# A change to a kernel

A Trainium2 kernel in raw Bass. Each change is traced through the code before it is run; then its result is given, and at the end why.

## The inputs

From the reference program:

~~~python
D_MODEL = 1024
BATCH = 1
SEQ = 256
DEPTH = 1
DEC_BATCH = 8
DEC_SEQ = 8
PAST_LEN = 1024
PAGE_SIZE = 128
HEAD_DIM = 64
N_HEADS = D_MODEL // HEAD_DIM
A_HEADS = N_HEADS // 2
B_HEADS = N_HEADS - A_HEADS
B_KV_HEADS = 2
B_GROUP = B_HEADS // B_KV_HEADS
A_PATTERNS = ((128, 1), (512, 4), (2048, 16))
A_BUF_MAX = 2048
CMP_LEN = 32
CMP_STRIDE = 16
CMP_HID = 256
SEL_BLOCK = 64
SEL_TOPN = 16
WIN = 512
BAND_BLOCK = 128
SEL_QBLOCK = 16
ROPE_THETA = 500000.0
ROT_DIM = HEAD_DIM // 4
ATTN_SCALE = HEAD_DIM ** -0.5
PEER_HEADS = 8
PEER_KEYS = 128
PEER_EXPERTS = PEER_KEYS * PEER_KEYS
PEER_DK = 256
PEER_TOPK = 16
PEER_CHUNK = 256
LN_EPS = 1e-5
DN_ALPHA = (2 * DEPTH) ** 0.25
DN_BETA = (8 * DEPTH) ** -0.25
PROJ_SIZES = (A_HEADS * HEAD_DIM,) * 3 + (B_HEADS * HEAD_DIM,) + (B_KV_HEADS * HEAD_DIM,) * 6 + (3 * B_HEADS,)
PROJ_DIM = sum(PROJ_SIZES)
kernel_name = 'hymba_longnet_nsa_peer'
~~~

The reference program's inputs, by name, type and shape:

~~~text
x_prompt: float32 [1, 256, 1024]
x_sample: float32 [8, 8, 1024]
cache_a_k: float32 [1, 8, 1024, 8, 64]
cache_a_v: float32 [1, 8, 1024, 8, 64]
cache_cmp_k: float32 [1, 80, 128, 2, 64]
cache_cmp_v: float32 [1, 80, 128, 2, 64]
cache_sel_k: float32 [1, 80, 128, 2, 64]
cache_sel_v: float32 [1, 80, 128, 2, 64]
cache_win_k: float32 [1, 8, 512, 2, 64]
cache_win_v: float32 [1, 8, 512, 2, 64]
page_table: int32 [8, 8]
w_in: float32 [1, 1024, 2840]
w_o: float32 [1, 1024, 1024]
cmp_pe_k: float32 [1, 32, 64]
cmp_w1_k: float32 [1, 2048, 256]
cmp_w2_k: float32 [1, 256, 64]
cmp_pe_v: float32 [1, 32, 64]
cmp_w1_v: float32 [1, 2048, 256]
cmp_w2_v: float32 [1, 256, 64]
ln1_g: float32 [1, 1024]
ln1_b: float32 [1, 1024]
ln2_g: float32 [1, 1024]
ln2_b: float32 [1, 1024]
peer_wq: float32 [1, 1024, 2048]
peer_k1: float32 [1, 8, 128, 128]
peer_k2: float32 [1, 8, 128, 128]
peer_u: float32 [1, 16384, 1024]
peer_v: float32 [1, 16384, 1024]
~~~

## The kernel

This version passes the check below. Parts that the changes do not touch are left out, as marked.

~~~python
from contextlib import ExitStack
import numpy as np
import concourse.bass as bass
from concourse import mybir
F32 = mybir.dt.float32
F32R = mybir.dt.float32r
BF16 = mybir.dt.bfloat16
I32 = mybir.dt.int32
U32 = mybir.dt.uint32
ALU = mybir.AluOpType
ACT = mybir.ActivationFunctionType
AX = mybir.AxisListType
class Names:
    pass
P = 128
D = 1024
KD = D // P
SEQ = 256
NB = 8
NT = 8
ROWS = SEQ + NB * NT
TILES = 3
RT = [P, P, NB * NT]
PAST = 1024
# ... lines 25 to 30 left out
ROT = HD // 4
HALF = ROT // 2
# ... lines 33 to 54 left out
def project_block(nc, d, t, s):
    with ExitStack() as ctx:
        sb = lambda n, sh, dt=F32: ctx.enter_context(nc.sbuf_tensor(n, sh, dt))
        xT = t.big[:, 0:KD * ROWS].rearrange("p (k n) -> p k n", k=KD)
# ... lines 59 to 155 left out
        def _(act):
            def evac(n):
                if n:
                    act.wait_ge(s["evac"], 3 * n)
                for i in range(TILES):
# ... lines 161 to 168 left out
                    src = ps[3 * (n % 2) + i]
# ... lines 170 to 193 left out
        def _(ve):
            cos = lambda i: c0[:, P + HALF * i:P + HALF * (i + 1)]
            sin = lambda i: c0[:, P + HALF * (TILES + i):P + HALF * (TILES + i + 1)]
            def split(u):
                n, x = steps[u]
                c = 2 * WCOLS[n]
                ve.wait_ge(s["w_hi"], u + 1)
                if n == 0:
                    k = slice(2 * x, 2 * x + 2)
                    ve.tensor_tensor(xh[:, k, ROWS:HWC], xT[:, k, SEQ:ROWS], xh[:, k, SEQ:ROWS].bitcast(F32), ALU.subtract)
                    ve.tensor_tensor(xl[:, k], xT[:, k, 0:SEQ], xh[:, k, 0:SEQ].bitcast(F32), ALU.subtract)
                if u >= 2:
                    ve.wait_ge(s["w_used"], u - 1)
                ve.tensor_tensor(wl[:, u % 2, 0:c], w[u % 3][:, 0:c], wh[:, u % 2, 0:c].bitcast(F32), ALU.subtract).then_inc(s["w_lo"], 1)
# ... lines 208 to 218 left out
            def turn_rope(i):
# ... lines 220 to 224 left out
                x1, x2 = z[:, :, 0:HALF], z[:, :, HALF:ROT]
# ... lines 226 to 270 left out
def keep_copy(gp, d, s, c):
    b, x = c // 10, c % 10
    r = slice(32 * (x % 4), 32 * (x % 4 + 1))
    if x < 4:
        dst, src = d.keep_ak[b, r], d.a_k[b, r, :, NT:PAST]
    elif x < 8:
        r = slice(r.start, min(r.stop, P - 1))
        dst, src = d.keep_av[b, r], d.a_v[b, r.start + 1:r.stop + 1]
    elif x == 8:
        dst, src = d.keep_wk[b], d.w_k[b, :, NT:512]
    else:
        dst, src = d.keep_wv[b], d.w_v[b, 2:P]
    gp.dma_start(dst, src).then_inc(s["kept"], 16)
def load_cmp_pages(eng, t, d, s, slot, first, places=range(PAGES)):
# ... lines 285 to 288 left out
def compress_block(nc, d, t, s):
    with ExitStack() as ctx:
        sb = lambda n, sh, dt=F32: ctx.enter_context(nc.sbuf_tensor(n, sh, dt))
# ... lines 292 to 311 left out
        def _(pe):
            pe.wait_ge(s["w1"], 64)
            def hidden(u):
                b, a = units[u]
                pe.wait_ge(s[f"cmp_pg{b % 2}"], 16 * PAGES * (b // 2 + 1))
                if u >= 2:
                    pe.wait_ge(s["cmp_gelu"], 2 * (u - 1))
                pages_n = PAGES if b else PAGES + 3
                n = 8 * pages_n
                for h in range(2):
                    for c in range(CMP_W1):
                        rhs = pages[:, b % 2, 0:pages_n, a, :, c % 8, :].rearrange("p g k b -> p k g b")
                        o = ph[u % 2][:, h, :, 1:1 + n] if c < 8 else ph[u % 2][:, h, :, 0:n]
                        mm = pe.matmul(o.rearrange("p k (g b) -> p k g b", b=8), w1[a][:, c, h * P:(h + 1) * P], rhs,
                                       start=(c == 0), stop=(c == CMP_W1 - 1), skip_group_check=True)
                mm.then_inc(s["cmp_hid"], 1)
# ... lines 328 to 398 left out
NSEL = 17
def attention_block(nc, d, t, s, front):
    with ExitStack() as ctx:
        sb = lambda n, sh, dt=F32: ctx.enter_context(nc.sbuf_tensor(n, sh, dt))
# ... lines 403 to 429 left out
        x1 = wk[0:64, 512:512 + NB * NSEL]
# ... lines 431 to 438 left out
        bank = lambda i: t.psum[:, i]
        KINDS = ["A", "cmp", "sel", "win"]
        units = [(i, c, k) for i in range(2) for c in range(4) for k in KINDS]
        NU = len(units)
# ... lines 443 to 638 left out
        def _(act):
# ... lines 640 to 646 left out
            def p_out(u):
# ... lines 648 to 651 left out
                src = bank(4 + u % 2)[0:kr, :].rearrange("p (e x q) -> p e x q", e=2, x=2)[:, :, 0:nk, :]
# ... lines 653 to 717 left out
        def _(ve):
# ... lines 719 to 795 left out
            ve.tensor_copy(x1[:], bank(2)[0:64, 0:NB * NSEL]).then_inc(s["i_pc"], 1)
            ve.wait_ge(s["i_mm"], 4)
            ve.tensor_scalar(imp[:], bank(7)[0:64, 0:NB * NSEL].rearrange("p (b j) -> p b j", j=NSEL)[:, :, 14:0:-1], -1.0, None, ALU.mult).then_inc(s["i_sel"], 1)
# ... lines 799 to 807 left out
            ve.tensor_tensor(pen[:, :, 1:15], ca[0:64, CA_RV:CA_RV + 14].unsqueeze(1).broadcast_to([64, NB, 14]),
                             tif[:].unsqueeze(2).broadcast_to([64, NB, 14]), ALU.is_equal).then_inc(s["i_sel"], 1)
            ve.wait_ge(s["i_sel"], 3 + 2 * NB)
            ve.tensor_scalar(pen[:, :, 1:15], pen[:, :, 1:15], NEG, None, ALU.mult).then_inc(s["i_pen"], 1)
# ... lines 812 to 816 left out
            def negmax(b, n):
# ... lines 818 to 820 left out
                ve.tensor_reduce(z, v, AX.X, ALU.max, negate=True).then_inc(s["s_max"], 1)
            def normed(b):
# ... lines 823 to 827 left out
                ve.tensor_tensor(stB[:, b, :, 3], stB[:, b, :, 2], gs[:, b, 1:3], ALU.mult).then_inc(s["s_fac"], 1)
# ... lines 829 to 833 left out
                ve.tensor_scalar(z, o[0:64, P:2 * P], gs[:, b, 0:1], None, ALU.mult).then_inc(s["s_branch"], 1)
                ve.tensor_scalar(oA[:, q, :], o[:, 0:P], stA[:, b, 2:3], None, ALU.mult)
                ve.wait_ge(s["s_branch"], 2 * b + 1)
                ve.scalar_tensor_tensor(z, o[0:64, 2 * P:3 * P], stB[:, b, 0, 3:4], z, ALU.mult, ALU.add).then_inc(s["s_branch"], 1)
                ve.wait_ge(s["s_branch"], 2 * b + 2)
                ve.scalar_tensor_tensor(z, o[0:64, 3 * P:4 * P], stB[:, b, 1, 3:4], z, ALU.mult, ALU.add).then_inc(s["s_normed"], 1)
# ... lines 840 to 867 left out
TOPK = 16
PAIRS = [TOPK // (a + 1) for a in range(8)]
POFF = [sum(PAIRS[:a]) for a in range(9)]
NPAIR = POFF[8] + 8
HU = 2 * NH + NH // 2
LOW = -3e38
class Norm:
    def __init__(self, s, first, x, psum, y, lnp, bn, mv):
        self.s, self.first, self.x, self.psum, self.y, self.lnp, self.bn, self.mv = s, first, x, psum, y, lnp, bn, mv
    def moments(self, ve, i):
        s, T, r = self.s, self.first + i, RT[i]
        x, y, bn, mv = self.x(i), self.y(i), self.bn, self.mv
        for h in range(2):
            c = slice(512 * h, 512 * (h + 1))
            ve.scalar_tensor_tensor(y[:, c], x[:, c], ALPHA, self.psum(i, h), ALU.mult, ALU.add).then_inc(s["ln_sum"], 1)
# ... lines 883 to 890 left out
        ve.tensor_scalar(mv[0:r, i, 2:3], mv[0:r, i, 1:2], EPS, None, ALU.add).then_inc(s["ln_var"], 1)
# ... lines 892 to 895 left out
    def factors(self, ve, i):
# ... lines 897 to 900 left out
        ve.scalar_tensor_tensor(mv[:, 3:4], mv[:, 0:1], -1.0, mv[:, 2:3], ALU.mult, ALU.mult).then_inc(s["ln_fac"], 1)
# ... lines 902 to 905 left out
    def gain(self, eng, i, h):
        s, T, r, c = self.s, self.first + i, RT[i], slice(512 * h, 512 * (h + 1))
        mid, end = [("ln_lg", "ln_l"), ("ln_rg", "ln_r")][h]
        y = self.y(i)[:, c]
        eng.wait_ge(s["ln_scaled"], T + 1)
        if T and h:
            eng.wait_ge(s[end], T)
# ... lines 913 to 918 stand in the diff
        wo = t.big[:].rearrange("p (k n) -> p k n", k=KD)
        xr = sb("x_rows", [P, TILES, D])
        ln = sb("ln1", [P, 2, D])
# ... lines 922 to 928 stand in the diff
        ix = sb("top_idx", [P, 2, 4, TOPK], U32)
        ixf = sb("top_idxf", [P, 2, 4, TOPK])
        i128 = sb("top_idx128", [P, 2, 2, TOPK])
        cv = sb("pair_vals", [P, 2, NPAIR])
        cv2 = sb("pair_vals2", [P, 2, NPAIR])
        ci = sb("pair_ids", [P, 2, 2, NPAIR])
# ... lines 935 to 941 stand in the diff
        den = sb("gate_sum", [P, 2, HU])
        cT = sb("ids_turned", [P, ROWS])
        gT = sb("gates_turned", [P, ROWS])
# ... lines 945 to 949 left out
        OT, x1, ident = t.OT, t.x1, t.c0[:, 0:P]
        bank = lambda i: t.psum[:, i]
        norm = Norm(s, 0, lambda i: xr[0:RT[i], i, :], lambda i, h: bank(2 * i + h)[0:RT[i], :], lambda i: x1[0:RT[i], i, :], ln, bn, mv)
# ... lines 953 to 958 stand in the diff
                sp.dma_start(xr[0:RT[i], i, :], d.x_rows[P * i:P * i + RT[i], :]).then_inc(s["ld_xr"], 16)
# ... lines 960 to 962 left out
            sp.dma_start(ky[:], d.peer_keys).then_inc(s["ld_ky"], 16)
# ... lines 964 to 981 stand in the diff
                    for k in range(KD):
# ... lines 983 to 986 left out
                mm.then_inc(s["o_mm"], 1)
# ... lines 988 to 998 left out
            for g in range(4):
# ... lines 1000 to 1007 left out
                for i, l in by_group[g]:
# ... lines 1009 to 1011 left out
                    for j in range(4):
                        for r0, q in ([(0, 4 * l + j)] if i < 2 else [(0, 4 * l + j), (64, 4 * l + 8 + j)]):
# ... lines 1014 to 1019 stand in the diff
                h = slice(8 * i, min(8 * i + 8, HU))
                n = 16 * (h.stop - h.start)
                pe.transpose(bank(4 + i)[0:n, 0:P], ids[:, h].rearrange("p h k -> p (h k)"), ident)
                pe.transpose(bank(4 + i)[0:n, P:2 * P], bv[:, h].rearrange("p h k -> p (h k)"), ident).then_inc(s["id_turn"], 1)
        @block.scalar
        def _(act):
# ... lines 1026 to 1028 left out
            for x in range(2 * TILES):
                i, c = x // 2, 4 * (x % 2)
                act.wait_ge(s["x_turn"], x + 1)
                act.activation(xT[:, c:c + 4, P * i:P * i + RT[i]], bank(6 + x % 2).rearrange("p (c q) -> p c q", q=P)[:, :, 0:RT[i]],
                               ACT.Copy).then_inc(s["x_out"], 1)
            act.wait_ge(s["x_out"], 6)
            for g in range(4):
                for j in range(4 * g, 4 * g + 4):
                    act.wait_ge(s["q_mm"], j + 1)
                    act.activation(qT[:, j, :], bank(j % 2)[:, 0:ROWS], ACT.Copy).then_inc(s["q_out"], 1)
                for x in by_group[g]:
                    u = units.index(x)
                    act.wait_ge(s["sc_mm"], u + 1)
# ... lines 1042 to 1049 stand in the diff
        def _(gp):
            gp.wait_ge(s["ld_xr"], 80)
            for i in range(TILES):
                norm.gain(gp, i, 1)
            gp.wait_ge(s["ln_r"], TILES)
            for u in range(len(units)):
# ... lines 1056 to 1067 left out
                if u >= 2:
                    gp.wait_ge(s["id_mul"], u - 1)
                gp.tensor_scalar(i128[:, q], z[:, :, 0, :], float(P), None, ALU.mult).then_inc(s["pr128"], 1)
# ... lines 1071 to 1074 left out
                gp.tensor_tensor(ci[:, q, :, POFF[8]:NPAIR], i128[:, q, :, 8:16], z[:, :, 1, 0].unsqueeze(2).broadcast_to([P, 2, 8]), ALU.add)\
                  .then_inc(s["pair"], 1)
                gp.wait_ge(s["pair"], u + 1)
# ... lines 1078 to 1084 stand in the diff
        @block.vector
        def _(ve):
            ve.wait_ge(s["ld_ky"], 32)
            ve.tensor_copy(iop[:], io[:].unsqueeze(2).broadcast_to([P, NPAIR, TOPK])).then_inc(s["g_den"], 1)
            ve.wait_ge(s["g_den"], 1)
            ve.wait_ge(s["ld_xr"], 80)
            for i in range(TILES):
                r = RT[i]
                ve.wait_ge(s["o_mm"], i + 1)
# ... lines 1094 to 1096 left out
            def top16(n, base, src, src2, vals, idxs, names):
                a, b, c = names
                for j in range(n):
                    ve.max(vals(j)[:, 0:8], src(j)).then_inc(s[a], 1)
                ve.wait_ge(s[a], base + n)
                for j in range(n):
                    ve.max_index(idxs(j)[:, 0:8], vals(j)[:, 0:8], src(j))
                    ve.match_replace(src2(j), vals(j)[:, 0:8], src(j), LOW).then_inc(s[b], 1)
# ... lines 1105 to 1107 left out
                ve.wait_ge(s[a + "b"], base + n)
                for j in range(n):
# ... lines 1110 to 1116 stand in the diff
                if u >= 2:
                    ve.wait_ge(s["pair_v"], u - 1)
# ... lines 1119 to 1132 left out
                if u >= 2:
                    ve.wait_ge(s["id_mul"], u - 1)
                ve.tensor_tensor(eq[:, q], iop[:].unsqueeze(1).broadcast_to([P, 2, NPAIR, TOPK]),
                                 bf[:].unsqueeze(2).broadcast_to([P, 2, NPAIR, TOPK]), ALU.is_equal).then_inc(s["id_eq"], 1)
# ... lines 1137 to 1141 left out
            ve.tensor_reduce(den[:, 0], bv[:], AX.X, ALU.add).then_inc(s["g_den"], 1)
# ... lines 1143 to 1145 left out
            ve.tensor_tensor(bv[:], bv[:], over(den[:, 0]), ALU.mult).then_inc(s["g_fin"], 1)
# ... lines 1147 to 1159 left out
            def after(ins):
                step[0] += 1
                ins.then_inc(s["split"], 1)
                ve.wait_ge(s["split"], step[0])
# ... lines 1164 to 1175 left out
NE = 128
GT = 8
GRP = 64
HWC = TILES * P
assert ROWS + RT[2] == HWC
# ... lines 1181 to 1186 stand in the diff
        sb = lambda n, sh, dt=F32: ctx.enter_context(nc.sbuf_tensor(n, sh, dt))
        W = sb("gate_matrix", [P, 2, NE, GRP])
        Wt = sb("gate_tile", [P, 2, P])
        us = t.big[:, 0:2 * D].rearrange("p (s n) -> p s n", s=2)
# ... lines 1191 to 1205 stand in the diff
        Z = sb("sample_weights", [P, 2, 2, 32])
        bn = sb("ln2_bn", [P, 12])
        mv = sb("ln2_mv", [P, TILES, 4])
        block = ctx.enter_context(nc.Block())
        bank = lambda i: t.psum[:, i]
        slot = lambda q: t.psum[:, 2 * q:2 * q + 2].rearrange("p b n -> p (b n)")
        YS, ST, H = bank(4), bank(5), bank(6)
        x1 = lambda i: t.x1[0:RT[i], i, :]
        ident = t.c0[:, 0:P]
        ysl = gr[0:64, 0, 0:512]
        sums = lambda i, h: bank(2 * i + h) if i < 2 else (YS[0:64, :], ysl)[h]
# ... lines 1217 to 1252 stand in the diff
                    sp.wait_ge(s[done], TILES + i + 1)
                    sp.dma_start(d.o_y[P * i:P * i + RT[i], c], x1(i)[:, c]).then_inc(s["st_y"], 16)
            sp.wait_ge(s["st_y"], 96)
        @block.tensor
        def _(pe):
            pe.sem_inc(s["c_mm"], 2)
            pe.sem_inc(s["y_mm"], 1)
            def product1(n, q):
                pe.wait_ge(s["u_lo"], n + 1)
                pe.wait_ge(s["gelu"], n)
                for k in range(KD):
                    kc = slice(k * P, (k + 1) * P)
                    pe.matmul(H[:, 0:SEQ], uh[:, q, kc], x1h[:, k, :], start=(k == 0), stop=False)
# ... lines 1266 to 1274 stand in the diff
                        for h in range(2):
                            mm = pe.matmul(bank(2 * i + h), a[:, q, r], b[:, q, 512 * h:512 * (h + 1)], start=False,
                                           stop=stop and x == 2, skip_group_check=True)
                    if stop:
                        mm.then_inc(s["y_done"], 1)
                if not stop:
                    mm.then_inc(s["y_mm"], 1)
            def gate_rows(c, q):
                out = slot(q)
                pe.wait_ge(s["onehot"], c + 1)
                pe.wait_ge(s["W_out"], c + 1)
                for r in range(GT):
                    mm = pe.matmul(out[:, r * NE:(r + 1) * NE], A[:, q, r, :], E[:, q, r, :], start=True, stop=True)
                mm.then_inc(s["c_mm"], 1)
            def sample_values(b):
                pe.wait_ge(s["v_gates"], b + 1)
                for x in range(UN):
                    pe.wait_ge(s[f"ld_g{x}"], b * 16 + 16 * 17)
                for e in range(2):
                    for g in range(2):
                        for h in range(2):
                            o = 64 * h + 32 * g
                            mm = pe.matmul(YS[o:o + 32, :], Z[:, e, g, :], gr[:, 2 * e + g, 512 * h:512 * (h + 1)], start=False, stop=False,
# ... lines 1298 to 1307 stand in the diff
                        pe.matmul(H[:, 0:SEQ], uh[:, 0, kc], x1h[:, k, :], start=(k == 0), stop=False)
                        pe.matmul(H[:, 0:SEQ], uh[:, 0, kc], x1l[:, k, :], start=False, stop=False)
# ... lines 1310 to 1395 stand in the diff
            def onehots(c, q):
                ve.wait_ge(s["c_mm"], c + 1)
                ve.tensor_tensor(E[:, q], iof.unsqueeze(1).broadcast_to([P, GT, NE]),
                                 t.i2[:, bass.ds(c * GT, GT)].unsqueeze(2).broadcast_to([P, GT, NE]), ALU.is_equal)
                for r in range(GT):
                    one = bass.ds(c * GT + r, 1)
                    ins = ve.tensor_scalar(A[:, q, r], iof, t.i1[:, one], t.gt[:, one], ALU.is_equal, ALU.mult)
                ins.then_inc(s["onehot"], 1)
# ... lines 1404 to 1438 stand in the diff
                    ve.tensor_tensor(hs[:], hs[:], t.sg[:], ALU.mult).then_inc(s["n_gate"], 1)
# ... lines 1440 to 1450 stand in the diff
            for i in range(2):
                ve.wait_ge(s["y_done"], i + 1)
# ... lines 1453 to 1462 left out
        def _(gp):
            def gather_u(m):
                gp.indirect_dma_start(gr[:, m % UN, :], None, d.peer_u_rows, bass.IndirectOffsetOnAxis(t.uix[:, m:m + 1], 0))\
                  .then_inc(s[f"ld_g{m % UN}"], 16)
            def gather_v(b, x):
                r = 32 * (x % 2) + 2 * b + x // 2
                gp.indirect_dma_start(gr[:, x, :], None, d.peer_v.rearrange("a p n -> (a p) n"), bass.IndirectOffsetOnAxis(t.vix[:, r:r + 1], 0))\
                  .then_inc(s[f"ld_g{x}"], 16)
# ... lines 1471 to 1476 stand in the diff
            for b in range(16):
                for x in range(UN):
                    if b:
                        gp.wait_ge(s["v_mm"], b)
                    else:
                        gp.wait_ge(s["dots"], 60 + x + 1)
                    gather_v(b, x)
                if b:
                    for e in range(2):
                        ins = gp.memset(Z[:, e, :, 2 * b - 2 + e], 0.0)
                    ins.then_inc(s["v_clear"], 1)
                else:
                    gp.wait_ge(s["n_turned"], 2)
                gp.wait_ge(s["v_clear"], b + 1)
                for e in range(2):
                    ins = gp.tensor_copy(Z[:, e, :, 2 * b + e], sT[:, 2 * b + e:NS:32])
                ins.then_inc(s["v_gates"], 1)
# ... lines 1494 to 1528 left out
def layouts(x):
# ... lines 1530 to 1536 left out
    qa, ka, va, qb, kc, vc, ks, vs, kw, vw, gl = [w[:, cut[i]:cut[i + 1]] for i in range(11)]
# ... lines 1538 to 1573 left out
s_sel_used s_branch s_normed s_out_turned s_OT i_pc i_mm i_dve i_sel i_pen ld_wo0 ld_wo1 ld_xr ld_ky ld_wq0 ld_wq1 ld_wq2
ld_wq3 o_mm x_turn x_out x_hi x_lo q_mm q_out sc_mm sc_out ln_sum ln_st ln_mean ln_var ln_root ln_fac ln_scaled ln_lg
# ... lines 1576 to 1582 stand in the diff
        s = {n: ctx.enter_context(nc.semaphore(n)) for n in SEMS}
        t = Names()
        t.psum = ctx.enter_context(nc.psum_tensor("psum", [P, 8, 512], F32))
        t.c0 = sb("c0", [P, C0_W])
        t.OT = sb("OT", [P, KD, ROWS])
        t.big = sb("big", [P, KD * D])
# ... lines 1589 to 1598 left out
        with ExitStack() as c1:
            front = {n: c1.enter_context(nc.semaphore(n)) for n in FRONT_SEMS}
# ... lines 1601 to 1609 left out
        attention_block(nc, d, t, s, front)
# ... lines 1611 to 1616 stand in the diff
        t.gt = sb("gates_of", [P, SEQ])
# ... lines 1618 to 1622 left out
def kernel(**inputs):
# ... lines 1624 to 1628 left out
    for n, v in arrays.items():
        d.__dict__[n] = nc.dram_tensor("in_" + n, v.shape, mybir.dt.from_np(v.dtype), kind="ExternalInput").ap()
    for n, shape in OUTS.items():
# ... lines 1632 to 1637 stand in the diff
    new = lambda a: a[SEQ:].reshape(1, NB, NT, -1, HD)
    old = lambda a: a[:SEQ].reshape(1, 1, SEQ, -1, HD)
    kc, vc, vs, vw = [o["o_kv"][:, P * i:P * (i + 1)] for i in range(4)]
# ... lines 1641 to 1651 left out
~~~

## The check

Each version is built for the chip and then run in the instruction-level simulator with its race detector on. The run must end, and the outputs must be finite and agree with the reference within bounds. A version can fail by a data race, a semaphore race, a deadlock, NaN or inf, wrong values, a read of memory that it has not written, or a refusal by the build. The simulator fills memory that was never written with NaN and refuses most reads of bytes that still belong to an earlier tile.

## Change 1, to the kernel above

~~~diff
--- before.py
+++ after.py
@@ -913,6 +913,20 @@
         eng.tensor_tensor(y, y, self.lnp[0:r, 0, c], ALU.mult).then_inc(s[mid], 1)
         eng.wait_ge(s[mid], T + 1)
         eng.tensor_tensor(y, y, self.lnp[0:r, 1, c], ALU.add).then_inc(s[end], 1)
+EARLY, EARLY_R = 32, 16
+def early_hidden(pe, t, s, n, m, u):
+    if not isinstance(n, int) or n >= 2:
+        pe.wait_ge(s["hp_out"], n - 1)
+    for k in range(KD):
+        mm = pe.matmul(t.psum[:, 7, SEQ * m:SEQ * (m + 1)], u[:, k * P:(k + 1) * P], t.xT[:, k, 0:SEQ], start=(k == 0), stop=(k == KD - 1))
+    mm.then_inc(s["hp_mm"], 1)
+def early_out(act, d, t, s, n, m, stored=None):
+    act.wait_ge(s["hp_mm"], n + 1)
+    if stored is not None or n >= 2:
+        act.wait_ge(s[f"st_h{m}"], 16 * (n // 2) if stored is None else stored)
+    act.activation(t.hp[:, m], t.psum[:, 7, SEQ * m:SEQ * (m + 1)], ACT.Copy).then_inc(s["hp_out"], 1)
+    act.wait_ge(s["hp_out"], n + 1)
+    act.dma_start(d.early[bass.ds(n, 1)].rearrange("a p r -> p (a r)"), t.hp[:, m]).then_inc(s[f"st_h{m}"], 16)
 def route_block(nc, d, t, s):
     with ExitStack() as ctx:
         sb = lambda n, sh, dt=F32: ctx.enter_context(nc.sbuf_tensor(n, sh, dt))
@@ -922,7 +936,7 @@
         wq = sb("wq_ring", [P, 4, KD, P])
         ky = sb("peer_keys", [P, HH, P])
         qT = sb("peer_q", [P, HH, ROWS])
-        xT = sb("x1T", [P, KD, ROWS])
+        xT = t.xT
         sc = sb("peer_scores", [P, 3, 4, P])
         sc2 = sb("peer_scores2", [P, 4, P])
         v = sb("top_vals", [P, 2, 4, TOPK])
@@ -935,7 +949,7 @@
         bi = sb("best_idx", [P, 2, TOPK], U32)
         bf = sb("best_idxf", [P, 2, TOPK], BF16)
         eq = sb("best_onehot", [P, 2, 2, NPAIR, TOPK], BF16)
-        pi = sb("onehot_ids", [P, 2, 2, NPAIR, TOPK])
+        pi = sb("onehot_ids", [P, 2, 2, TOPK, NPAIR])
         iop = sb("iota_wide", [P, NPAIR, TOPK], BF16)
         bv = sb("best_vals", [P, HU, TOPK])
         ids = sb("expert_ids", [P, HU, TOPK])
@@ -953,6 +967,9 @@
         by_group = [[(0, 0), (1, 0)], [(0, 1), (1, 1)], [(0, 2), (1, 2), (2, 0)], [(0, 3), (1, 3), (2, 1)]]
         units = [x for g in by_group for x in g]
         head = lambda u: 8 * units[u][0] + 2 * units[u][1]
+        after_unit = {4: 0, 5: 1, 6: 2}
+        def load_early(sp, n):
+            sp.dma_start(t.big[:, n % 4 * D:(n % 4 + 1) * D], d.peer_u[4 * n]).then_inc(s[f"ld_p{n % 4}"], 16)
         @block.sync
         def _(sp):
             for i in range(TILES):
@@ -964,18 +981,25 @@
             for j in range(HH):
                 if j >= 4:
                     sp.wait_ge(s["q_mm"], j - 3)
+                if j == 8:
+                    sp.wait_ge(s["o_mm"], TILES)
+                    for n in range(4):
+                        load_early(sp, n)
                 sp.dma_start(wq[:, j % 4], d.peer_wq[j]).then_inc(s[f"ld_wq{j % 4}"], 16)
             sp.wait_ge(s["ln_l"], TILES)
             sp.wait_ge(s["ln_r"], TILES)
             sp.dma_start(t.x1[64:P, 2, :], t.x1[0:64, 2, :]).then_inc(s["x1_twice"], 16)
-            for m in range(2):
-                sp.dma_start(t.big[:, m * D:(m + 1) * D], d.peer_u[m]).then_inc(s[f"ld_u{m}"], 16)
-                sp.dma_start(t.big[:, (2 + m) * D:(3 + m) * D], d.peer_v[m]).then_inc(s[f"ld_v2{m}"], 16)
             sp.dma_start(t.big[:, BIG_IOTA:BIG_IOTA + P], d.iota).then_inc(s["iota_in"], 16)
             sp.dma_start(t.big[:, 4 * D:5 * D], d.ln2_g.partition_broadcast(P)).then_inc(s["ld_ln2"], 16)
             sp.dma_start(t.big[:, 5 * D:6 * D], d.ln2_b.partition_broadcast(P)).then_inc(s["ld_ln2"], 16)
+            for n in range(4, EARLY_R):
+                sp.wait_ge(s["hp_mm"], n - 3)
+                load_early(sp, n)
         @block.tensor
         def _(pe):
+            def early(n):
+                pe.wait_ge(s[f"ld_p{n % 4}"], 16 * (n // 4 + 1))
+                early_hidden(pe, t, s, n, n % 2, t.big[:, n % 4 * D:(n % 4 + 1) * D])
             for i in range(TILES):
                 r = slice(P * i, P * i + RT[i])
                 for h in range(2):
@@ -1014,6 +1038,10 @@
                             mm = pe.matmul(bank(2 + u % 2)[r0:r0 + RT[i], j * P:(j + 1) * P], qT[:, q, P * i:P * i + RT[i]], ky[:, q, :],
                                            start=True, stop=True)
                     mm.then_inc(s["sc_mm"], 1)
+                    if u in after_unit:
+                        early(after_unit[u])
+            for n in range(len(after_unit), EARLY_R):
+                early(n)
             pe.wait_ge(s["id_sum"], len(units))
             pe.wait_ge(s["g_fin"], 1)
             for i in range(TILES):
@@ -1042,8 +1070,12 @@
                     if u >= 3:
                         act.wait_ge(s["top2"], 4 * (u - 2))
                     act.activation(sc[:, u % 3], bank(2 + u % 2).rearrange("p (j n) -> p j n", n=P), ACT.Copy).then_inc(s["sc_out"], 1)
+                    if u in after_unit:
+                        early_out(act, d, t, s, after_unit[u], after_unit[u] % 2)
                 if g == 0:
                     act.activation(t.x1h[:], xT[:, :, 0:SEQ], ACT.Copy).then_inc(s["x_hi"], 1)
+            for n in range(len(after_unit), EARLY_R):
+                early_out(act, d, t, s, n, n % 2)
             act.wait_ge(s["g_sub"], 1)
             act.activation(bv[:], bv[:], ACT.Exp).then_inc(s["g_exp"], 1)
         @block.gpsimd
@@ -1078,7 +1110,7 @@
                 gp.wait_ge(s["id_eq"], u + 1)
                 if u >= 2:
                     gp.wait_ge(s["id_sum"], u - 1)
-                gp.tensor_tensor(pi[:, q], eq[:, q], ci[:, q].unsqueeze(3).broadcast_to([P, 2, NPAIR, TOPK]), ALU.mult).then_inc(s["id_mul"], 1)
+                gp.tensor_tensor(pi[:, q].rearrange("p h k n -> p h n k"), eq[:, q], ci[:, q].unsqueeze(3).broadcast_to([P, 2, NPAIR, TOPK]), ALU.mult).then_inc(s["id_mul"], 1)
                 if u == 0:
                     gp.wait_ge(s["x_hi"], 1)
                     gp.tensor_tensor(t.x1l[:], xT[:, :, 0:SEQ], t.x1h[:].bitcast(F32), ALU.subtract).then_inc(s["x_lo"], 1)
@@ -1110,7 +1142,7 @@
                     ve.max_index(idxs(j)[:, 8:16], vals(j)[:, 8:16], src2(j)).then_inc(s[c], 1)
             def ids_of(u):
                 ve.wait_ge(s["id_mul"], u + 1)
-                ve.tensor_reduce(ids[:, head(u):head(u) + 2], pi[:, u % 2].rearrange("p h n k -> p h k n"), AX.X, ALU.add).then_inc(s["id_sum"], 1)
+                ve.tensor_reduce(ids[:, head(u):head(u) + 2], pi[:, u % 2], AX.X, ALU.add).then_inc(s["id_sum"], 1)
             for u in range(len(units)):
                 q = u % 2
                 ve.wait_ge(s["sc_out"], u + 1)
@@ -1181,6 +1213,7 @@
 BIG_HG = 6 * D
 BIG_IOTA = BIG_HG + 4 * SEQ
 UN = 4
+UP = 8
 NS = NB * NT
 def expert_block(nc, d, t, s):
     with ExitStack() as ctx:
@@ -1191,15 +1224,18 @@
         vs = t.big[:, 2 * D:4 * D].rearrange("p (s n) -> p s n", s=2)
         ln = t.big[:, 4 * D:6 * D].rearrange("p (s n) -> p s n", s=2)
         uh, ul = sb("u_hi", [P, 2, D], F32R), sb("u_lo", [P, 2, D], F32R)
+        with ExitStack() as only:
+            A = only.enter_context(nc.sbuf_tensor("gated_i1", [P, 2, GT, P], F32))
+            up = only.enter_context(nc.sbuf_tensor("early_u", [P, 2, D], F32))
         vh, vl = sb("v_hi", [P, 2, D], F32R), sb("v_lo", [P, 2, D], F32R)
         hg = t.big[:, BIG_HG:BIG_HG + 2 * SEQ].rearrange("p (s n) -> p s n", s=2)
         hw = t.big[:, BIG_HG + 2 * SEQ:BIG_HG + 4 * SEQ].rearrange("p (s n) -> p s n", s=2)
         hwh, hwl = sb("gated_hi", [P, 2, SEQ], F32R), sb("gated_lo", [P, 2, SEQ], F32R)
         E = t.OT[:].rearrange("p k n -> p (k n)")[:, 0:2 * GT * NE].rearrange("p (s r j) -> p s r j", s=2, r=GT)
-        A = sb("gated_i1", [P, 2, GT, P])
         iof = t.big[:, BIG_IOTA:BIG_IOTA + P]
         gr = sb("gathered", [P, 4, D])
         junk = sb("products", [P, D], BF16)
+        none = junk[:, 0:512]
         h4 = sb("sample_h4", [P, UN])
         hs = sb("sample_h", [P, 64])
         sT = sb("sample_gated_turned", [P, NS])
@@ -1217,36 +1253,57 @@
         norm = Norm(s, TILES, x1, sums, x1, ln, bn, mv)
         x1h, x1l = t.x1h, t.x1l
         GROUPS, STEPS = SEQ // GRP, GRP // GT
+        NU = NE - EARLY
+        POS = NE // UP
+        def plain(k):
+            return 3 * (k // 4) + k % 4 - 1
         @block.sync
         def _(sp):
-            def load_u(n, m):
+            def load_u(n, p, m):
                 sp.wait_ge(s["u_lo"], n - 1)
-                sp.dma_start(us[:, m], d.peer_u[bass.ds(n, 1)].rearrange("a p n -> p (a n)")).then_inc(s[f"ld_u{m}"], 16)
-            def load_v(n, m):
-                sp.wait_ge(s["v_lo"], n - 1)
-                sp.dma_start(vs[:, m], d.peer_v[bass.ds(n, 1)].rearrange("a p n -> p (a n)")).then_inc(s[f"ld_v2{m}"], 16)
-            def load_w(n, m):
-                sp.wait_ge(s["hw"], n + 1)
-                sp.dma_start(Wt[:, m], d.gate_w[bass.ds(n, 1)].rearrange("a p r -> p (a r)")).then_inc(s[f"ld_w{m}"], 16)
-            for n in range(2, 4):
-                load_u(n, n % 2)
+                sp.dma_start(us[:, m], d.peer_u[bass.ds(p, 1)].rearrange("a p n -> p (a n)")).then_inc(s[f"ld_u{m}"], 16)
+            def load_v(p, m):
+                sp.wait_ge(s["v_lo"], p - 1)
+                sp.dma_start(vs[:, m], d.peer_v[bass.ds(p, 1)].rearrange("a p n -> p (a n)")).then_inc(s[f"ld_v2{m}"], 16)
+            def load_w(p, m):
+                sp.wait_ge(s["hw"], p + 1)
+                sp.dma_start(Wt[:, m], d.gate_w[bass.ds(p, 1)].rearrange("a p r -> p (a r)")).then_inc(s[f"ld_w{m}"], 16)
+            def load_h(e, m):
+                sp.dma_start(t.hp[:, m], d.early[bass.ds(e, 1)].rearrange("a p r -> p (a r)")).then_inc(s[f"ld_h{m}"], 16)
+            for m in range(2):
+                sp.dma_start(us[:, m], d.peer_u[m + 1]).then_inc(s[f"ld_u{m}"], 16)
+            for m in range(2):
+                sp.dma_start(vs[:, m], d.peer_v[m]).then_inc(s[f"ld_v2{m}"], 16)
             for g in range(2):
                 sp.wait_ge(s["W_out"], STEPS * (g + 1) + 2)
                 for x in range(4):
                     n = slice(32 * x, 32 * (x + 1))
                     sp.dma_start(d.gate_w[n, :, GRP * g:GRP * (g + 1)].rearrange("n p r -> p n r"), W[:, g, n, :]).then_inc(s[f"st_w{g}"], 16)
+                load_u(g + 2, 3 + 2 * g, g)
             for g in range(2):
                 sp.wait_ge(s[f"st_w{g}"], 64)
-            for n in range(2):
-                load_w(n, n)
-            with sp.Fori(0, NE // 2 - 2) as i:
-                for m in range(2):
-                    load_w(i * 2 + (m + 2), m)
-                    load_v(i * 2 + (m + 2), m)
-                    load_u(i * 2 + (m + 4), m)
-            for n in range(NE - 2, NE):
-                load_w(n, n % 2)
-                load_v(n, n % 2)
+            for p in range(2):
+                load_w(p, p)
+            for m in range(2):
+                sp.wait_ge(s[f"st_h{m}"], 8 * EARLY)
+            for m in range(2):
+                load_h(m, m)
+            def body(i, k, left):
+                p = i * UP + k
+                if left > 2:
+                    load_w(p + 2, k % 2)
+                    load_v(p + 2, k % 2)
+                n = i * 6 + plain(k)
+                if k % 4 == 0 and left > 8:
+                    sp.wait_ge(s["hw"], p + 3)
+                    load_h(i * 2 + (k // 4 + 2), k // 4)
+                elif k % 4 and left > 4 + (k % 4 == 3):
+                    load_u(n + 4, p + (5 if k % 4 < 3 else 6), plain(k) % 2)
+            with sp.Fori(0, POS - 1) as i:
+                for k in range(UP):
+                    body(i, k, NE)
+            for k in range(UP):
+                body(POS - 1, k, UP - k)
             for i in range(TILES):
                 for h, done in enumerate(("ln_l", "ln_r")):
                     c = slice(512 * h, 512 * (h + 1))
@@ -1266,9 +1323,9 @@
                     pe.matmul(H[:, 0:SEQ], uh[:, q, kc], x1l[:, k, :], start=False, stop=False)
                     mm = pe.matmul(H[:, 0:SEQ], ul[:, q, kc], x1h[:, k, :], start=False, stop=(k == KD - 1))
                 mm.then_inc(s["h_mm"], 1)
-            def product2(n, q, stop):
-                pe.wait_ge(s["hw_lo"], n + 3)
-                pe.wait_ge(s["v_lo"], n + 1)
+            def product2(p, q, stop):
+                pe.wait_ge(s["hw_lo"], p + 3)
+                pe.wait_ge(s["v_lo"], p + 1)
                 for i in range(2):
                     r = slice(i * P, (i + 1) * P)
                     for x, (a, b) in enumerate(((hwh, vh), (hwh, vl), (hwl, vh))):
@@ -1298,10 +1355,13 @@
                                            skip_group_check=True)
                 mm.then_inc(s["v_mm"], 1)
             for g in range(GROUPS):
-                with pe.Fori(0, STEPS // 2) as i:
-                    for q in range(2):
-                        gate_rows(i * 2 + (STEPS * g + q), q)
-                if g == 0:
+                with pe.Fori(0, STEPS // 4) as i:
+                    for x in range(2):
+                        for q in range(2):
+                            gate_rows(i * 4 + (STEPS * g + 2 * x + q), q)
+                        pe.wait_ge(s[f"ld_p{x}"], i * 16 + (4 * EARLY_R + 32 * g + 16))
+                        early_hidden(pe, t, s, i * 2 + (EARLY_R + 4 * g + x), x, up[:, x])
+                if g == 1:
                     pe.wait_ge(s["u_lo"], 1)
                     for k in range(KD):
                         kc = slice(k * P, (k + 1) * P)
@@ -1310,86 +1370,92 @@
                         mm = pe.matmul(H[:, 0:SEQ], ul[:, 0, kc], x1h[:, k, :], start=False, stop=(k == KD - 1))
                     mm.then_inc(s["h_mm"], 1)
             product1(1, 1)
-            pe.wait_ge(s["zero"], 2)
+            pe.wait_ge(s["zero"], 1)
             pe.wait_ge(s["W_out"], GROUPS * STEPS + 2)
             for i in range(5):
-                mm = pe.matmul(bank(i), hwh[:, 1, 0:P], vh[:, 1, 0:512], start=True, stop=False, skip_group_check=True)
+                mm = pe.matmul(bank(i), none[:, 0:P], none, start=True, stop=False, skip_group_check=True)
             mm.then_inc(s["y_mm"], 1)
-            def body(half, n, k, i):
-                product2(n, k % 2, False)
-                product1(n + 2, k % 2)
-                if half and k == UN - 1:
-                    sample_values(i)
             for half in range(2):
                 if half:
                     pe.wait_ge(s["n_gate"], 1)
                     pe.transpose(ST[0:64, 0:P], hs[:], ident).then_inc(s["n_turn"], 1)
-                with pe.Fori(0, NE // 2 // UN - half) as i:
-                    for k in range(UN):
-                        body(half, i * UN + (NE // 2 * half + k), k, i)
-            sample_values(NE // 2 // UN - 1)
-            for k in range(UN):
-                product2(NE - UN + k, k % 2, k == UN - 1)
-                if k < UN - 2:
-                    product1(NE - UN + k + 2, k % 2)
+                with pe.Fori(0, POS // 2 - half) as i:
+                    for k in range(UP):
+                        product2(i * UP + (NE // 2 * half + k), k % 2, False)
+                        if k % 4:
+                            product1(i * 6 + (NU // 2 * half + plain(k) + 2), plain(k) % 2)
+                        if half and k % 4 == 3:
+                            sample_values(i * 2 + k // 4)
+            for k in range(UP):
+                if k % 4 == 0:
+                    sample_values(14 + k // 4)
+                product2(NE - UP + k, k % 2, k == UP - 1)
+                if k % 4 and plain(k) + 2 < 6:
+                    product1(NU - 6 + plain(k) + 2, plain(k) % 2)
         @block.scalar
         def _(act):
             act.sem_inc(s["W_out"], 2)
-            def u_hi(n, q, w):
+            def u_hi(q, w):
                 act.wait_ge(s[f"ld_u{q}"], w)
                 act.activation(uh[:, q], us[:, q], ACT.Copy).then_inc(s["u_hi"], 1)
-            def v_hi(n, q, w):
-                act.wait_ge(s[f"ld_v2{q}"], w)
-                act.wait_ge(s["y_mm"], n + 1)
+            def v_hi(p, q):
+                act.wait_ge(s[f"ld_v2{q}"], (p - q) * 8 + 16)
+                act.wait_ge(s["y_mm"], p + 1)
                 act.activation(vh[:, q], vs[:, q], ACT.Copy).then_inc(s["v_hi"], 1)
-            def W_out(c, g, i, q):
+            def W_out(c, g, r, q):
                 act.wait_ge(s["c_mm"], c + 3)
-                act.activation(W[:, g % 2, :, bass.ds(i * (2 * GT) + q * GT, GT)], slot(q).rearrange("p (r j) -> p j r", j=NE), ACT.Copy)\
+                act.activation(W[:, g % 2, :, bass.ds(r, GT)], slot(q).rearrange("p (r j) -> p j r", j=NE), ACT.Copy)\
                   .then_inc(s["W_out"], 1)
-            def loads(n, k):
-                return (n - k % 2) * 8 + 16
             def hidden(n, q):
                 act.wait_ge(s["h_mm"], n + 1)
-                act.wait_ge(s["hw"], n + 1)
                 act.activation(hg[:, q], H[:, 0:SEQ], ACT.Gelu_apprx_tanh).then_inc(s["gelu"], 1)
-            u_hi(0, 0, 16)
-            u_hi(1, 1, 16)
+            def hidden_early(e, m):
+                act.wait_ge(s[f"ld_h{m}"], (e - m) * 8 + 16)
+                act.activation(t.hp[:, m], t.hp[:, m], ACT.Gelu_apprx_tanh).then_inc(s["gelu_p"], 1)
             for g in range(GROUPS):
                 if g >= 2:
                     act.wait_ge(s[f"st_w{g - 2}"], 64)
-                with act.Fori(0, STEPS // 2) as i:
-                    for q in range(2):
-                        W_out(i * 2 + (STEPS * g + q), g, i, q)
+                with act.Fori(0, STEPS // 4) as i:
+                    for x in range(2):
+                        for q in range(2):
+                            W_out(i * 4 + (STEPS * g + 2 * x + q), g, i * (4 * GT) + (2 * x + q) * GT, q)
+                        early_out(act, d, t, s, i * 2 + (EARLY_R + 4 * g + x), x, i * 16 + (8 * EARLY_R + 32 * g))
                 if g == 0:
+                    u_hi(0, 16)
+                    u_hi(1, 16)
+                if g == 1:
                     hidden(0, 0)
-            def body(half, n, k, i, end=UN):
+            hidden_early(0, 0)
+            def body(i, p, k, n, half, left=NE):
                 q = k % 2
-                v_hi(n, q, loads(n, k))
-                act.wait_ge(s["hw"], n + 3)
+                v_hi(p, q)
+                act.wait_ge(s["hw"], p + 3)
                 act.activation(hwh[:, q, :], hw[:, q, :], ACT.Copy).then_inc(s["hw_hi"], 1)
-                if end > 2:
-                    u_hi(n + 2, q, loads(n + 2, k))
-                if not half and k == UN - 1:
-                    act.wait_ge(s["dots"], n + 1)
-                    act.activation(hs[:, bass.ds(i * UN, UN)], h4[:], ACT.Copy).then_inc(s["dots_kept"], 1)
-                if end > 1:
-                    hidden(n + 1, 1 - q)
+                m = plain(k) % 2
+                if k % 4 and left > 2 + (k % 4 > 1):
+                    u_hi(m, (n - m) * 8 + 32)
+                if not half and k % 4 == UN - 1:
+                    act.wait_ge(s["dots"], p + 1)
+                    act.activation(hs[:, bass.ds(i * UP + (k - 3), UN)], h4[:], ACT.Copy).then_inc(s["dots_kept"], 1)
+                if k % 4 and left > 1:
+                    hidden(n + 1, 1 - m)
+                if k % 4 == 3 and left > 1:
+                    hidden_early(i * 2 + (POS * half + k // 4 + 1), 1 - k // 4)
             for half in range(2):
                 if half:
                     act.wait_ge(s["dots_kept"], 17)
                     act.activation(hs[:], hs[:], ACT.Gelu_apprx_tanh).then_inc(s["n_gelu"], 1)
-                with act.Fori(0, NE // 2 // UN - half) as i:
-                    for k in range(UN):
-                        body(half, i * UN + (NE // 2 * half + k), k, i)
-            for k in range(UN):
-                body(1, NE - UN + k, k, None, UN - k)
+                with act.Fori(0, POS // 2 - half) as i:
+                    for k in range(UP):
+                        body(i, i * UP + (NE // 2 * half + k), k, i * 6 + (NU // 2 * half + plain(k)), half)
+            for k in range(UP):
+                body(POS // 2 - 1, NE - UP + k, k, NU - 6 + plain(k), 1, UP - k)
             for i in range(TILES):
                 norm.root(act, i)
                 norm.scale(act, i)
         @block.vector
         def _(ve):
-            for z in (hwh[:, 1, 0:P], vh[:, 1, 0:512]):
-                ve.memset(z.bitcast(F32), 0.0).then_inc(s["zero"], 1)
+            ve.memset(none, 0.0).then_inc(s["zero"], 1)
             ve.wait_ge(s["iota_in"], 16)
             ve.sem_inc(s["hw"], 2)
             ve.sem_inc(s["hw_lo"], 2)
@@ -1404,35 +1470,43 @@
             def u_lo(n, q):
                 ve.wait_ge(s["u_hi"], n + 1)
                 ve.tensor_tensor(ul[:, q], us[:, q], uh[:, q].bitcast(F32), ALU.subtract).then_inc(s["u_lo"], 1)
-            def v_lo(n, q):
-                ve.wait_ge(s["v_hi"], n + 1)
+            def v_lo(p, q):
+                ve.wait_ge(s["v_hi"], p + 1)
                 ve.tensor_tensor(vl[:, q], vs[:, q], vh[:, q].bitcast(F32), ALU.subtract).then_inc(s["v_lo"], 1)
-            u_lo(0, 0)
-            u_lo(1, 1)
-            with ve.Fori(0, GROUPS * STEPS // 2) as i:
-                for q in range(2):
-                    onehots(i * 2 + q, q)
-            def body(half, n, k, i, end=UN):
-                q = k % 2
-                ve.wait_ge(s["gelu"], n + 1)
-                ve.wait_ge(s["hw_lo"], n + 1)
-                ve.wait_ge(s[f"ld_w{q}"], (n - q) * 8 + 16)
-                ve.tensor_tensor(hw[:, q, 0:P], hg[:, q, 0:P], Wt[:, q], ALU.mult)
-                ve.tensor_tensor(hw[:, q, P:SEQ].rearrange("p (g r) -> p g r", g=2), hg[:, q, P:SEQ].rearrange("p (g r) -> p g r", g=2),
-                                 W[:, :, bass.ds(n, 1), :].rearrange("p g a r -> p g (a r)"), ALU.mult).then_inc(s["hw"], 1)
-                v_lo(n, q)
-                ve.wait_ge(s["hw_hi"], n + 1)
+            for g in range(GROUPS):
+                with ve.Fori(0, STEPS // 2) as i:
+                    for q in range(2):
+                        onehots(i * 2 + (STEPS * g + q), q)
+                if g == 1:
+                    u_lo(0, 0)
+                    u_lo(1, 1)
+            def body(i, p, k, n, half, left=NE):
+                q, m = k % 2, plain(k) % 2
+                if k % 4:
+                    ve.wait_ge(s["gelu"], n + 1)
+                    src = hg[:, m]
+                else:
+                    ve.wait_ge(s["gelu_p"], i * 2 + (POS * half + k // 4 + 1))
+                    src = t.hp[:, k // 4]
+                ve.wait_ge(s["hw_lo"], p + 1)
+                ve.wait_ge(s[f"ld_w{q}"], (p - q) * 8 + 16)
+                ve.tensor_tensor(hw[:, q, 0:P], src[:, 0:P], Wt[:, q], ALU.mult)
+                ve.tensor_tensor(hw[:, q, P:SEQ].rearrange("p (g r) -> p g r", g=2), src[:, P:SEQ].rearrange("p (g r) -> p g r", g=2),
+                                 W[:, :, bass.ds(p, 1), :].rearrange("p g a r -> p g (a r)"), ALU.mult).then_inc(s["hw"], 1)
+                v_lo(p, q)
+                ve.wait_ge(s["hw_hi"], p + 1)
                 ve.tensor_tensor(hwl[:, q], hw[:, q], hwh[:, q].bitcast(F32), ALU.subtract).then_inc(s["hw_lo"], 1)
-                if end > 2:
-                    u_lo(n + 2, q)
+                if k % 4 and left > 2 + (k % 4 > 1):
+                    u_lo(n + 2, m)
                 if not half:
-                    ve.wait_ge(s[f"ld_g{k}"], (n - k) * 4 + 16)
-                    if k == 0:
-                        ve.wait_ge(s["dots_kept"], i)
-                    ve.tensor_tensor_reduce(junk[:], gr[:, k], t.x1[:, 2, :], 1.0, 0.0, ALU.mult, ALU.add, h4[:, k:k + 1]).then_inc(s["dots"], 1)
+                    ve.wait_ge(s[f"ld_g{k % 4}"], (p - k % 4) * 4 + 16)
+                    if k % 4 == 0:
+                        ve.wait_ge(s["dots_kept"], i * 2 + k // 4)
+                    ve.tensor_tensor_reduce(junk[:], gr[:, k % 4], t.x1[:, 2, :], 1.0, 0.0, ALU.mult, ALU.add, h4[:, k % 4:k % 4 + 1]).then_inc(s["dots"], 1)
             ve.wait_ge(s["x1_twice"], 16)
             ve.sem_inc(s["dots_kept"], 1)
             ve.wait_ge(s["W_out"], GROUPS * STEPS + 2)
+            ve.wait_ge(s["y_mm"], 2)
             for half in range(2):
                 if half:
                     ve.wait_ge(s["n_gelu"], 1)
@@ -1440,11 +1514,11 @@
                     ve.wait_ge(s["n_turn"], 1)
                     ve.tensor_copy(sT[0:64, :], ST[0:64, 0:NS]).then_inc(s["n_turned"], 1)
                     ve.tensor_copy(sT[64:P, :], ST[0:64, NS:P]).then_inc(s["n_turned"], 1)
-                with ve.Fori(0, NE // 2 // UN - half) as i:
-                    for k in range(UN):
-                        body(half, i * UN + (NE // 2 * half + k), k, i)
-            for k in range(UN):
-                body(1, NE - UN + k, k, None, UN - k)
+                with ve.Fori(0, POS // 2 - half) as i:
+                    for k in range(UP):
+                        body(i, i * UP + (NE // 2 * half + k), k, i * 6 + (NU // 2 * half + plain(k)), half)
+            for k in range(UP):
+                body(POS // 2 - 1, NE - UP + k, k, NU - 6 + plain(k), 1, UP - k)
             ve.wait_ge(s["ld_ln2"], 32)
             ve.wait_ge(s["v_mm"], 16)
             ve.tensor_copy(ysl, YS[64:P, :]).then_inc(s["y_low"], 1)
@@ -1471,6 +1545,10 @@
             for m in range(UN):
                 gather_u(m)
             gp.memset(Z[:], 0.0).then_inc(s["v_clear"], 1)
+            for n in range(EARLY_R, EARLY):
+                if n >= EARLY_R + 2:
+                    gp.wait_ge(s["hp_mm"], n - 1)
+                gp.dma_start(up[:, n % 2], d.peer_u[4 * n]).then_inc(s[f"ld_p{n % 2}"], 16)
             for m in range(UN, 64):
                 gp.wait_ge(s["dots"], m - UN + 1)
                 gather_u(m)
@@ -1576,7 +1654,8 @@
 ln_l ln_rg ln_r top topr topb top2 ixf be ber beb bei pr128 pair pair_v bf g_sub g_exp g_den g_fin id_eq id_mul id_sum
 id_turn id_out split y_done ld_u0 ld_u1 ld_v20 ld_v21 ld_ln2 y_low u_hi u_lo v_hi v_lo h_mm gelu hw hw_hi hw_lo y_mm c_mm
 W_out onehot zero iota_in st_y""".split()
-LATE_SEMS = """x1_twice ld_g0 ld_g1 ld_g2 ld_g3 dots dots_kept n_gelu n_gate n_turn n_turned v_mm v_clear v_gates st_w0 st_w1 ld_w0 ld_w1""".split()
+LATE_SEMS = """x1_twice ld_g0 ld_g1 ld_g2 ld_g3 dots dots_kept n_gelu n_gate n_turn n_turned v_mm v_clear v_gates st_w0 st_w1 ld_w0 ld_w1
+ld_p0 ld_p1 ld_p2 ld_p3 hp_mm hp_out st_h0 st_h1 ld_h0 ld_h1 gelu_p""".split()
 def build(nc, d, upto=9):
     with ExitStack() as ctx:
         sb = lambda n, sh, dt=F32: ctx.enter_context(nc.sbuf_tensor(n, sh, dt))
@@ -1611,6 +1690,8 @@
         att.close()
         s.update({n: ctx.enter_context(nc.semaphore(n)) for n in LATE_SEMS})
         t.x1 = sb("x1", [P, TILES, D])
+        t.xT = sb("x1T", [P, KD, ROWS])
+        t.hp = sb("early_hidden", [P, 2, SEQ])
         t.x1h, t.x1l = sb("x1_hi", [P, KD, SEQ], F32R), sb("x1_lo", [P, KD, SEQ], F32R)
         t.i1 = sb("i1", [P, SEQ])
         t.i2 = sb("i2", [P, SEQ])
@@ -1632,6 +1713,7 @@
         d.__dict__[n] = nc.dram_tensor(n, shape, F32, kind="ExternalOutput").ap()
     d.gate_rows = nc.dram_tensor("gate_rows", (NB * NT, 24), F32, kind="Internal").ap()
     d.gate_w = nc.dram_tensor("gate_w", (NE, P, P), F32, kind="Internal").ap()
+    d.early = nc.dram_tensor("early_hidden_of", (EARLY, P, SEQ), F32, kind="Internal").ap()
     build(nc, d)
     r = run_bass_kernel_spmd(nc, [{"in_" + n: v for n, v in arrays.items()}], core_ids=[0]).results[0]
     o = {n: r[n] for n in OUTS}
~~~

### Trace

1. Hunks in order.
- `early_hidden` and `early_out` are new: PSUM bank 7 halves, `t.hp`, `d.early`, semaphores `hp_mm`, `hp_out`, `st_h0/1`.
- `xT` becomes `t.xT`; `pi` gets layout `[.., TOPK, NPAIR]`.
- `load_early` fills `t.big` slots 0–3 on `ld_p0..3`; the first u/v loads leave `route_block`.
- PE and ACT in `route_block` run early units 0–15.
- `expert_block`: `A` and `up` are allocated in an inner `ExitStack` that closes before `vh, vl`; `none` is a view of `junk`.
- The SP, PE, ACT and DVE loops are re-cut to `UP = 8`; every fourth expert uses `t.hp`.
- GpSimd loads `up` for n = 16..31.
- Eleven semaphores, `t.xT`, `t.hp` and `d.early` are added.

2. `pi`: GpSimd writes through `"p h k n -> p h n k"` and DVE reduces the innermost n. The sum is unchanged, and the partition dimension stays dim 0.

3. Route, `t.big` slots. Is `wo` still read when the early loads land? `sp.wait_ge(s["o_mm"], TILES)` precedes them, so no. The load of n ≥ 4 waits `hp_mm >= n - 3`: n=4 needs unit 0 done (slot 0), n=15 needs 12, unit 11 (slot 3). PE waits `ld_p{n%4} >= 16*(n//4+1)`: 16 for n=0, 64 for n=15. Each slot has one DMA in flight.
Can SP block at j=8? `o_mm` rises before any `q_mm`, and SP has already waited for `q_mm >= 5`. No cycle.

4. Bank 7 in route. ACT's earlier x copies from `bank(6 + x % 2)` finish before `x_out >= 6`, and `q_out`, then `sc_mm`, follow. Early unit 0 comes after u=4, so those reads are complete. ACT's writes of `xT` are covered by the same chain; PE's own wait lies in lines left out.

5. Bank 7 between early units. Both halves, `t.psum[:, 7, SEQ * m:SEQ * (m + 1)]`, lie in one 2 KiB bank on all 128 partitions. PE unit n waits `hp_out >= n - 1`, so the copies 0..n−2 are done. Copy n−1 reads the other half of bank 7 and waits only `hp_mm >= n`.
- n=1 (after u=5): PE has no `hp_out` wait. PE's `sc_mm` for u=5 waits in lines left out, probably on `sc_out` of u=3, which precedes copy 0 on ACT.
- n=4, in the tail loop `for n in range(len(after_unit), EARLY_R): early(n)`: the only waits are `ld_p0 >= 32` and `hp_out >= 3`. The load behind `ld_p0` waits `hp_mm >= 1` only. Copy 3 is released by `hp_mm >= 4`, and at that same moment PE may start unit 4 into columns 0:256 while ACT reads columns 256:512.
- n=15: `hp_out >= 14` leaves copy 14 unordered against the matmuls of unit 15.

The Trainium skill, page "PSUM — Partial Sum Buffer", states that a TensorE write and a ScalarE read on one bank × quadrant collide even at disjoint columns, and that guarding must be by bank, not by address. All lines of this loop are printed and none orders PE unit n after copy n−1. The pair is an unordered same-bank access on every unit of the tail.
The `start=(k == 0)` clear touches bits only, and the other half's group is complete by then, so the values in each half are not hurt by the flags.

6. Bank 7 in `expert_block`. Unit n follows two `gate_rows`, which wait `W_out >= c + 1`. For g=0, i=0, x=1 (n=17): c=3 needs `W_out >= 4`, which with the preset of 2 means copies c=0,1. On ACT the early copy 16 comes after `W_out` c=1, so it is not covered, and `hp_out >= 16` covers only copy 15. The same conflict recurs here, later in time. H is bank 6 and the slots are banks 0–3, so neither is involved.

7. `t.hp` and `st_h`. In route the copy n waits `st_h{m} >= 16*(n//2)`: n=2 needs 16, the store of n=0. In expert, `stored = i*16 + 128 + 32g`: n=16 needs 128, eight stores on slot 0; n=31 (g=3, i=1) needs 240, fifteen stores. SP waits `8 * EARLY = 256` on both before `load_h`, which matches sixteen stores each. These counts close.

8. `ld_p` in expert. Route leaves 64 on `ld_p0`. PE waits `i*16 + 64 + 32g + 16`: 80 for n=16, 192 for n=30, which is 64 + 8×16. GpSimd's load n waits `hp_mm >= n - 1`, so unit n−2 has read the slot. `ld_p0/1` are raised by SP DMAs first and GpSimd DMAs later, across a block boundary; the Trainium skill does not say that this is refused.

9. Aliasing of `A` and `up` with `vh`, `vl`. `A` is 2×8×128×4 = 8192 B, `up` is 8192 B, and `vh`, `vl` are 8192 B each, so after the inner stack closes they can take the same bytes. `v_hi(0)` waits `y_mm >= 1`, met by the preset. ACT has by then passed `c_mm >= 34` in the last `W_out` and `hp_mm >= 32` in the last `early_out`, so PE's reads of `A` and `up` are complete. `v_lo` waits `v_hi`. Every byte is written under the new name before it is read. The zero matmuls no longer read `vh`; they read `none`, set by `ve.memset(none, 0.0)` and awaited with `zero >= 1`. DVE overwrites `junk` only after `ve.wait_ge(s["y_mm"], 2)`.

10. u sequence. `plain(k)` for k=1,2,3,5,6,7 gives 0..5. Loads: `peer_u[1]`, `[2]`, then `[3]` and `[5]` as n=2,3. In the body, k=1 loads n=4 from p+5=6, k=2 loads 7, k=3 loads p+6=9. These are the experts not divisible by 4, in order, with slot n%2. In the tail only k=1,2 pass (left 7, 6 > 4; k=3 has 5 > 5 false), giving n=94, 95 = experts 126, 127. The total is 96.
`u_hi(m, (n-m)*8+32)` for n=0 waits 32, the second load on slot 0.

11. The wait `hw >= n + 1` is removed from `hidden`. `hidden(n+1)` writes `hg[:, 1-m]`, last read for unit n−1 at an earlier p; the body has already waited `hw >= p + 3`. Closed. `load_h` at k=0 waits `hw >= p + 3`, after DVE read `t.hp[:, 0]`, and DVE's read followed `gelu_p`. `hidden_early` at i=0, k=3 takes e=1, slot 1, wait 16; at k=7 e=2, slot 0, wait 32. DVE waits `gelu_p >= e + 1`.

12. Progress in the gate phase. `u_hi(0), u_hi(1)` run after ACT's group 0, DVE's `u_lo` after its group 1, and PE's wait for `u_lo >= 1` after its group 1. SP's `load_u(2)` waits `u_lo >= 1` after the `st_w0` stores are issued, so ACT's `st_w0` wait is not blocked. No cycle appears.

13. Space. `t.xT` (10240 B) now lives through `expert_block`, `t.hp` adds 2048 B, and `A` no longer takes separate room (−8192 B). The total cannot be formed from the printed lines.

14. Weighing. The counts, indices and aliasing of steps 7–12 close. The fault of step 5 comes first, in `route_block`: `pe.wait_ge(s["hp_out"], n - 1)` is one short for a shared bank, so PE writes bank 7 unordered against ACT's read of the other half, on every tail unit and again in step 6. If only bytes are compared the halves are disjoint and the version may pass; a space refusal is a smaller risk. The forecast is a PSUM bank conflict reported as a data race.

Verdict before the run: it fails with a data race (chance of passing: 27 in 100).

### Result

The version failed with a data race.

~~~text
PsumBankConflict: PSUM bank conflict (core 0): Activation READ(psum) and the earlier PE WRITE(psum) both use PSUM bank 7, partitions 0-31, and nothing orders them: the earlier instruction is PE instruction #2265 and engine Activation is only synchronized with PE instructions through #2255.
Prior Instruction I-6379 :  PE Matmult out=[dt.float32@psum_set+3840:[[4096, 128], [1, 256]]] in=[dt.float32@x1T_set+1600:[[2560, 128], [1, 256]], dt.float32@big_set+1664:[[8192, 128], [1, 128]]] start_tensor_calc=False stop_tensor_calc=False tile_size=(128, 128) tile_position=(0, 0) 
Current Instruction I-6664 : ACT Activation wait:S[hp_mm]>=1 out=[dt.float32@early_hidden_set:[[512, 128], [1, 256]]] in=[dt.float32@psum_set+3584:[[4096, 128], [1, 256]], 0, 1, 0] func=ActivationFunctionType.Copy  update:S[hp_out]++1
~~~

## Trying a fix

Step 5 found this fault. Offsets x1T_set+1600 and big_set+1664 place PE's #2265 in unit 1 at k=5; the ACT read at psum_set+3584, waiting hp_mm>=1, is copy 0. Unit 1 skips hp_out. Unit n needs hp_out >= n, from n=1 on; the shared helper mends both blocks.

~~~diff
--- before.py
+++ after.py
@@ -916,6 +916,6 @@
 EARLY, EARLY_R = 32, 16
 def early_hidden(pe, t, s, n, m, u):
-    if not isinstance(n, int) or n >= 2:
-        pe.wait_ge(s["hp_out"], n - 1)
+    if not isinstance(n, int) or n >= 1:
+        pe.wait_ge(s["hp_out"], n)
     for k in range(KD):
         mm = pe.matmul(t.psum[:, 7, SEQ * m:SEQ * (m + 1)], u[:, k * P:(k + 1) * P], t.xT[:, k, 0:SEQ], start=(k == 0), stop=(k == KD - 1))
~~~

Each unit now starts only after copy n-1, so PE and ACT alternate on bank 7 in both blocks. Copy n-1 depends only on unit n-1, earlier score or gate work and a store, so no cycle appears. No count elsewhere and no space changes. What remains is a second fault that the early stop hid, mainly in the re-cut expert loops or in `ld_p0` shared by two issuing engines; the printed counts make passing likelier. Chance of passing: 76 in 100.

The patched version stopped with an error in the simulator.

~~~text
RuntimeError: Attempt to update semaphore #237 ld_p0 in software dma but it must start at 0 and instead its value is 64
~~~

### A second try, on top of the first

The bank conflict is no longer reported; the run went on to a second fault that it had hidden. The message concerns `ld_p0`, semaphore #237: a software DMA found it at 64, not 0. In route, SP loads n=0, 4, 8, 12 raise it by 16 each, which gives the 64. GpSimd's added line `gp.dma_start(up[:, n % 2], ...)` then raises it at n=16; `ld_p1` would meet the same at n=17. Step 8 saw both issuers and passed them. GpSimd needs two semaphores still at 0. Renaming the four route slots to `ld_p2`, `ld_p3`, `ld_h0`, `ld_h1` leaves `ld_p0/1` to GpSimd and adds no semaphore. PE's wait loses its base of 64; ACT's wait on `ld_h`, raised only by SP, gains `4 * EARLY_R`.

~~~diff
--- before.py
+++ after.py
@@ -969,6 +969,7 @@
         head = lambda u: 8 * units[u][0] + 2 * units[u][1]
         after_unit = {4: 0, 5: 1, 6: 2}
+        early_in = [s[n] for n in ("ld_p2", "ld_p3", "ld_h0", "ld_h1")]
         def load_early(sp, n):
-            sp.dma_start(t.big[:, n % 4 * D:(n % 4 + 1) * D], d.peer_u[4 * n]).then_inc(s[f"ld_p{n % 4}"], 16)
+            sp.dma_start(t.big[:, n % 4 * D:(n % 4 + 1) * D], d.peer_u[4 * n]).then_inc(early_in[n % 4], 16)
         @block.sync
         def _(sp):
@@ -999,5 +1000,5 @@
         def _(pe):
             def early(n):
-                pe.wait_ge(s[f"ld_p{n % 4}"], 16 * (n // 4 + 1))
+                pe.wait_ge(early_in[n % 4], 16 * (n // 4 + 1))
                 early_hidden(pe, t, s, n, n % 2, t.big[:, n % 4 * D:(n % 4 + 1) * D])
             for i in range(TILES):
@@ -1360,5 +1361,5 @@
                         for q in range(2):
                             gate_rows(i * 4 + (STEPS * g + 2 * x + q), q)
-                        pe.wait_ge(s[f"ld_p{x}"], i * 16 + (4 * EARLY_R + 32 * g + 16))
+                        pe.wait_ge(s[f"ld_p{x}"], i * 16 + (32 * g + 16))
                         early_hidden(pe, t, s, i * 2 + (EARLY_R + 4 * g + x), x, up[:, x])
                 if g == 1:
@@ -1411,5 +1412,5 @@
                 act.activation(hg[:, q], H[:, 0:SEQ], ACT.Gelu_apprx_tanh).then_inc(s["gelu"], 1)
             def hidden_early(e, m):
-                act.wait_ge(s[f"ld_h{m}"], (e - m) * 8 + 16)
+                act.wait_ge(s[f"ld_h{m}"], (e - m) * 8 + (4 * EARLY_R + 16))
                 act.activation(t.hp[:, m], t.hp[:, m], ACT.Gelu_apprx_tanh).then_inc(s["gelu_p"], 1)
             for g in range(GROUPS):
~~~

GpSimd now raises `ld_p0/1` from 0: PE waits 16 for n=16 and 128 for n=30. `ld_h0/1` leave route at 64, so ACT waits 80 for e=0 and 320 for e=30, matching four route loads plus sixteen copies per slot. Each load still has its own slot semaphore, and neither space nor the semaphore total grows. A further hidden fault in the re-cut expert loops is the chief risk. Chance of passing: 80 in 100.

The patched version passed the check.

The run confirms that both patches together pass the check; the patched version was not run on a chip. They cure both faults and keep the change. Given up: the overlap of unit n with copy n−1. Fresh names in `LATE_SEMS` would also serve GpSimd, if semaphores remain. The first forecast's "depends only on" is false: copies from 20 on also follow `u_hi(0, 16)`, which waits for `ld_u0`. For the route block its "no cycle" also rests on waits of PE and DVE in lines left out; the run that passed bears it out.

## Why change 1 failed

The first fault is decided by the bank rule of the page that step 5 names: two engines must not use one bank × quadrant at once, even at disjoint columns. Before the change PE's `product1` filled one accumulator, `H`, and waited `gelu >= n`, that is, for the immediately preceding reader. By that page a chip would raise `PSUM_COLLISION` and could return wrong reads when the two overlap (not run).

The second fault is decided by the rule in the message: a semaphore that a software DMA raises must be at 0 when its first software DMA comes; the Trainium skill, page "DMA: Bandwidth & Descriptors", says more generally that a DMA semaphore is to be dedicated and must be 0 at its first DMA use. The second run refused GpSimd's software DMA for this reason. The message applies the rule to the first software DMA on the semaphore, so counts that continue correctly from SP's total do not meet it. Before the change the u loads were all issued by SP, on `ld_u0/1`, and GpSimd's gathers had `ld_g0` to `ld_g3`.

The trace in hindsight. Step 5 decided the first fault: it showed that `hp_out >= n - 1` leaves copy n−1 unordered. It left the n=1 case resting on a guess about left-out lines ("probably on `sc_out` of u=3") and proved the fault on n=4; the message shows that copy 0 against unit 1 was met first. Its "waits only `hp_mm >= n`" is false from copy 2 on: those copies wait for `st_h` too, which does not order unit n after copy n−1. That every tail unit conflicts, as steps 5 and 14 say, is not proved for n=3: ACT makes copy 2 before the `q_out` of group 3, and PE's waits in the score units before unit 3 are left out. Step 4 also leaned on left-out PE waits. The recurrence in step 6 goes through the same function and is removed by the same hunk.

Step 8 missed the second fault. Its counts were right, and it saw SP and GpSimd raise the same semaphores, but it passed over the line of the page named above, that a DMA semaphore is to be dedicated and 0 at its first DMA use; the refusal itself is the simulator's, in the message. Step 14's "close" therefore holds for its counts, not for its semaphores.

The first result settles step 14's doubt that only bytes are compared, and step 13's doubt on space, since the build went through. The pass of the patched version bears out the counts of steps 7, 10 and 11, apart from the base that the second patch adds to `ld_h`.

To carry over. When a change double-buffers matmul output in PSUM with a wait that reaches back two units, check that the two slots lie in different banks, or different quadrants; two column halves of one bank need the writer to wait for the immediately preceding reader. Where a semaphore may have been raised before its first software DMA, for instance by another engine's DMAs, check also that this first DMA finds it at 0, not only that the counts add up.
